# A change to a kernel

A Trainium2 kernel in raw Bass. Each change is traced through the code before it is run; then its result is given, and at the end why.

## The inputs

From the reference program:

~~~python
D_MODEL = 1024
BATCH = 1
SEQ = 512
DEPTH = 2
CHUNK = 64
Q_BLOCK = 128
N_MIXERS = 2
N_MLA_LAYERS = (DEPTH + 1) // 2
N_GDN_LAYERS = DEPTH // 2
MLA_HEADS = D_MODEL // 128
MLA_NOPE = 128
MLA_ROPE = 64
MLA_V = 128
MLA_Q_LORA = 3 * D_MODEL // 8
MLA_KV_LORA = D_MODEL // 4
ROPE_THETA = 10000.0
GDN_HEADS = D_MODEL // 128
GDN_DK = 128
GDN_DV = 128
GDN_CONV = 4
D_FF = 4 * D_MODEL
NORM_EPS = 1e-6
MAX_POS_OFFSET = 65536
kernel_name = 'hybrid_mla_gdn_sandwich_adaln'
~~~

The reference program's inputs, by name, type and shape:

~~~text
x: float32 [1, 512, 1024]
c: float32 [1, 1024]
positions: int32 [1, 512]
ada_w: float32 [2, 1024, 6144]
ada_b: float32 [2, 6144]
sandwich_g: float32 [2, 4, 1024]
mla_w_in: float32 [1, 1024, 704]
mla_q_norm_g: float32 [1, 384]
mla_kv_norm_g: float32 [1, 256]
mla_w_uq: float32 [1, 384, 1536]
mla_w_ukv: float32 [1, 256, 2048]
mla_w_o: float32 [1, 1024, 1024]
gdn_w_in: float32 [1, 1024, 4112]
gdn_conv_w: float32 [1, 4, 3072]
gdn_a_log: float32 [1, 8]
gdn_dt_bias: float32 [1, 8]
gdn_out_norm_g: float32 [1, 128]
gdn_w_o: float32 [1, 1024, 1024]
ffn_w1: float32 [2, 1024, 4096]
ffn_w2: float32 [2, 4096, 1024]
~~~

## The kernel

This version passes the check below. Parts that the changes do not touch are left out, as marked.

~~~python
from contextlib import ExitStack
import numpy as np
import concourse.bass as bass
from concourse import mybir
F32 = mybir.dt.float32
F32R = mybir.dt.float32r
I32 = mybir.dt.int32
ALU = mybir.AluOpType
ACT = mybir.ActivationFunctionType
AX = mybir.AxisListType
P = 128
D = 1024
SEQ = 512
KD = D // P
# ... lines 15 to 21 stand in the diff
NOPE = 128
KQ = Q_LORA // P
# ... lines 24 to 28 left out
QKV_W = 3 * D
ATT_SCALE = float((NOPE + ROPE) ** -0.5)
MASKED = -1e30
# ... lines 32 to 34 left out
V_CONV = V_SW + 64
N_VEC = V_CONV + 96
C_ID, C_TRI, C_MASK = 0, P, 2 * P
C_FREQ = C_MASK + LEVELS * P // 2
C_SIGN, C_EARLY, C_LATE = C_FREQ + 1, C_FREQ + 2, C_FREQ + 2 + P
N_CONST = C_LATE + P
def constants():
    out = np.zeros((P, N_CONST), np.float32)
    j, c = np.arange(P)[:, None], np.arange(P)[None, :]
# ... lines 44 to 50 stand in the diff
    freq = ROPE_THETA ** (-np.arange(half) / half)
    out[:, C_FREQ] = freq[np.arange(P) % half]
    out[:, C_SIGN] = np.where(np.arange(P) % ROPE < half, -1.0, 1.0)
# ... lines 54 to 61 left out
def build(nc, a, out):
# ... lines 63 to 67 left out
    with root:
        sems = {}
        def sem(name):
            if name not in sems:
                sems[name] = root.enter_context(nc.semaphore(name))
            return sems[name]
        def sb(stack, name, shape, dt=F32, side="left"):
            return stack.enter_context(nc.sbuf_tensor(name, shape, dt, side=side))
        bank = [root.enter_context(nc.psum_tensor(f"bank{i}", [P, 512], F32)) for i in range(8)]
# ... lines 77 to 82 left out
        const = sb(root, "const", [P, N_CONST])
# ... lines 84 to 89 left out
        ident = const[:, C_ID:C_ID + P]
        w_loaded = [sem("w_loaded0"), sem("w_loaded1")]
        w_hi_ready, w_lo_ready, tile_done = sem("w_hi_ready"), sem("w_lo_ready"), sem("tile_done")
        def load_weights(sp, n, src, g=0):
            if n >= 2:
                sp.wait_ge(w_lo_ready, n - 1 + 8 * g)
            at = 0
            for part in src if isinstance(src, list) else [src]:
                k, cols = part.shape[1:]
                dst = w_raw[n % 2][:, 0:size[n]].rearrange("p (k n) -> p k n", k=k)[:, :, at:at + cols]
# ... lines 100 to 106 left out
        def rest_weights(dve, n, g=0):
            dve.wait_ge(w_hi_ready, n + 1 + 8 * g)
            dve.tensor_tensor(w_lo[n % 2][:, 0:size[n]], w_raw[n % 2][:, 0:size[n]],
                              w_hi[n % 2][:, 0:size[n]].bitcast(F32), ALU.subtract).then_inc(w_lo_ready, 1)
# ... lines 111 to 119 left out
        def src_of(n):
            if n == N_UQ - 1:
                w, at = rows(a["mla_w_in"][0], KD), 256 * n
# ... lines 123 to 125 left out
            if n < N_UKV:
                w, at = rows(a["mla_w_uq"][0], KQ), 2 * (NOPE + ROPE) * (n - N_UQ)
# ... lines 128 to 135 left out
            if n < N_GWO:
                kind = (n - N_GDN) // 4
                at = 256 * ((n - N_GDN) % 4) + (D, 0, 2 * D, QKV_W + 2 * HEADS)[kind]
# ... lines 139 to 160 left out
        def load_ada(sp, m, g=0):
# ... lines 162 to 356 left out
        rope_t = [sb(low_stack, f"rope_t{i}", [P, SEQ], side="right") for i in range(2)]
# ... lines 358 to 515 left out
                def step(ins, n):
                    ins.then_inc(angle_step, 1)
                    dve.wait_ge(angle_step, n)
# ... lines 519 to 582 left out
        with nc.Block() as block:
# ... lines 584 to 631 left out
            def _(act):
                for n in range(N_UQ, N_WO):
                    round_weights(act, n + 1)
                    for i in range(2 if n < N_UKV else 8):
# ... lines 636 to 640 left out
                        else:
                            dst = v_tok[:, i - 4, 512 * (n - N_UKV):512 * (n - N_UKV + 1)]
# ... lines 643 to 660 left out
        with ExitStack() as st, nc.Block() as block:
# ... lines 662 to 665 left out
            inv_ready, prob_ready, turned, turned_copied = sem("inv_ready"), sem("prob_ready"), sem("turned"), sem("turned_copied")
# ... lines 667 to 763 left out
        def out_projection_parts(name, n0, s_hi, s_lo, ada_at, edge, s_ready=None):
# ... lines 765 to 833 left out
        def mlp(name, l, n0, f_hi, f_lo, with_ada):
# ... lines 835 to 838 left out
            relu = [sb(u_stack, f"{name}_relu{i}", [P, SEQ], side="right") for i in range(2)]
            usq = [sb(u_stack, f"{name}_usq{i}", [P, SEQ], side="right") for i in range(2)]
# ... lines 841 to 851 left out
            with nc.Block() as block:
# ... lines 853 to 927 left out
                def _(dve):
# ... lines 929 to 931 left out
                    def body(g, final):
                        for j in range(8):
# ... lines 934 to 947 left out
                            else:
                                for i in range(2):
# ... lines 950 to 952 left out
                                    dve.tensor_tensor(y[:, t - 8], y[:, t - 8], bank[4 + t % 2][:],
                                                      ALU.add).then_inc(y_added, 1)
# ... lines 955 to 958 left out
                            if not final or (j < 7 and n0 + 24 + j + 2 < N_END):
                                rest_weights(dve, n0 + j + 2, g)
                    groups(dve, body)
# ... lines 962 to 970 stand in the diff
            return v.unsqueeze(1).to_broadcast([P, TT, P])
        def over_cols(v):
            return v.unsqueeze(2).to_broadcast([P, TT, P])
        def halves(v, l, which):
            m = 1 << l
            return v.rearrange("p (b two m) -> p b two m", two=2, m=m)[:, :, which, :]
        def packed(v, l):
            return v.rearrange("p (b m) -> p b m", m=1 << l)
        def gdn(h_hi, h_lo):
            st = ExitStack()
            kt, ke, lt, inv_t, inv = (sb(st, v, [P, HEADS, SEQ]) for v in ("kt", "ke", "lt", "inv_t", "inv"))
            work = sb(st, "work", [P, 4, SEQ])
            state = sb(st, "state", [P, HEADS, P])
            v_conv = sb(st, "v_conv", [P, 2, SEQ])
            (g_, beta, g_cum, e_g, e_end, to_end, key_sq, key_ln, key_inv, g_key, kb_scale, ke_scale, q_eps, o_rms) = (
# ... lines 986 to 997 stand in the diff
            head_in = inv[:, 6, 320:336].rearrange("p (i h) -> p i h", h=HEADS)
            ba_f = inv[0:2 * HEADS, 7, :]
# ... lines 1000 to 1018 stand in the diff
                sem("scan_" + v) for v in ("o", "up", "state", "o_squared", "o_kept", "o_summed", "oz"))
            on_mean, on_root, on_inv, on_rows, on_scaled, on_hi, on_rest = (
                sem("on_" + v) for v in ("mean", "root", "inv", "rows", "scaled", "hi", "rest"))
# ... lines 1022 to 1028 left out
            def conv_dst(T):
                return kt[:, T] if T < FIRST_Q else q[:, T - FIRST_Q] if T < FIRST_V else v_conv[:, T % 2]
            def conv_tap(T, j):
                at = V_CONV + 24 * j + 8 * (1, 0, 2)[T // 8] + T % 8
# ... lines 1033 to 1038 stand in the diff
                    sp.dma_start(w_ba, rows(a["gdn_w_in"][0], KD)[:, :, QKV_W:QKV_W + 2 * HEADS]).then_inc(gate_in, 16)
                    for i, name in enumerate(("gdn_a_log", "gdn_dt_bias")):
                        sp.dma_start(head_in[:, i], a[name].to_broadcast([P, HEADS])).then_inc(gate_in, 16)
                    for n in (n0, n0 + 1):
                        load_weights(sp, n + 2, src_of(n + 2))
                    sp.wait_ge(x_new, 2 * KD)
# ... lines 1045 to 1061 stand in the diff
                    sp.dma_start(x[:].rearrange("p k t -> p (k t)"), x_kept).then_inc(x_back, 16)
                    op_sp(sp, 1)
                @block.tensor
                def _(pe):
                    def project(T, k):
                        if k == 0:
                            pe.wait_ge(w_lo_ready, n0 + T // 2 + 1)
                            if T - 2 >= FIRST_Z:
                                pe.wait_ge(z_done, T - 2 - FIRST_Z + 1)
# ... lines 1071 to 1078 left out
                    def sum_of(T):
                        pe.wait_ge(head_squared, T + 1)
                        if T == GROUP or T == FIRST_Q:
                            pe.wait_ge(norm_dve, 1 if T == GROUP else 5)
                        for t in range(TT):
                            at = 32 * (T // 8) + HEADS * t + T % 8
# ... lines 1085 to 1087 left out
                    def turn_k(h):
                        pe.wait_ge(conv_silu, h + 1)
                        pe.wait_ge(norm_dve, 4 if h < GROUP else 8)
                        pe.wait_ge(gate_step, 14)
                        pe.wait_ge(gate_act, 3)
                        if h:
                            pe.wait_ge(k_used, 2 * h)
                        for t in range(TT):
                            pe.transpose(row_bank[:, P * t:P * t + P], kb_scale[:, t, h:h + 1].to_broadcast([P, P]), ident)
                        for t in range(TT):
                            last = pe.transpose(k_bank[:, P * t:P * t + P], kt[:, h, P * t:P * t + P], ident)
# ... lines 1099 to 1118 stand in the diff
                            pe.wait_ge(v_scaled, h)
                        else:
                            pe.wait_ge(k_used, 2 * HEADS)
# ... lines 1122 to 1164 stand in the diff
                        if t == 1 and g == 0:
                            pe.wait_ge(v_scaled, HEADS)
# ... lines 1167 to 1172 left out
                    def new_values(t, g):
# ... lines 1174 to 1183 stand in the diff
                            r = work[:, g, P * i:P * i + P] if t else vb[:, h, 0:P]
                            last = pe.matmul(vn_bank[:, P * i:P * i + P], inv_t[:, h, P * t:P * t + P], r, start=True,
                                             stop=True)
                        last.then_inc(vn_ready, 1)
                    def outputs(t, g):
                        pe.wait_ge(vn_copied, 2 * t + g + 1)
# ... lines 1190 to 1196 stand in the diff
                            vn = work[:, 2 + g, P * i:P * i + P]
# ... lines 1198 to 1209 left out
                    def sum_outputs(t, g):
# ... lines 1211 to 1213 left out
                        for i, h in enumerate(heads_of(g)):
                            at = HEADS * t + h
# ... lines 1216 to 1228 left out
                    for T in range(2, SCAN_AT):
                        if 0 <= T - 3 < FIRST_V:
                            sum_of(T - 3)
                        if T == 6:
# ... lines 1233 to 1269 stand in the diff
                                last = pe.transpose(bank[2][:, 16 * t:16 * t + 16], ba_f[:, P * t:P * t + P],
                                                    ident[0:2 * HEADS, 0:2 * HEADS])
                            last.then_inc(gate_pe, 1)
                    def fill(s0, s1):
                        for s in range(s0, s1):
# ... lines 1275 to 1281 stand in the diff
                        if t:
# ... lines 1283 to 1310 left out
                    op_pe(pe)
# ... lines 1312 to 1340 stand in the diff
                        part = slice(0, P * (TT - 1))
                        pool.tensor_tensor(vb[:, h, part], vb[:, h, part], z[:, h, part], ALU.mult).then_inc(oz_ready, 1)
                    op_pool(pool)
                @block.scalar
                def _(act):
# ... lines 1346 to 1352 stand in the diff
                        act.wait_ge(conv_step, 3 * T + 3)
                        act.activation(conv_dst(T), conv_dst(T), ACT.Silu).then_inc(conv_silu, 1)
                    def square(T):
                        act.wait_ge(conv_silu, T + 1)
# ... lines 1357 to 1359 left out
                    def key_norm(g):
                        act.wait_ge(norm_dve, 4 * g + 1)
                        act.activation(group_of(key_ln, g), group_of(key_sq, g), ACT.Ln).then_inc(norm_act, 1)
                        act.wait_ge(norm_act, 2 * g + 1)
# ... lines 1364 to 1378 stand in the diff
                        act.activation(w_ba_hi[:], w_ba, ACT.Copy).then_inc(gate_act, 1)
# ... lines 1380 to 1450 left out
                def _(dve):
                    def step(ins, n):
                        ins.then_inc(gate_step, 1)
                        dve.wait_ge(gate_step, n)
# ... lines 1455 to 1457 left out
                    def convolve(T):
                        dve.wait_ge(conv_first, T + 1)
                        dst, ps = conv_dst(T), bank[T % 2]
                        for j in range(1, CONV):
                            if j > 1:
                                dve.wait_ge(conv_step, 3 * T + j - 1)
                            dve.scalar_tensor_tensor(dst[:, j:], ps[:, 0:SEQ - j], conv_tap(T, CONV - 1 - j), dst[:, j:],
                                                     ALU.mult, ALU.add).then_inc(conv_step, 1)
# ... lines 1466 to 1469 left out
                    def key_scales(g):
                        dve.wait_ge(norm_act, 2 * g + 2)
                        dve.wait_ge(gate_act, 9)
                        dve.scalar_tensor_tensor(group_of(g_key, g), group_of(key_ln, g), 0.5, group_of(g_cum, g),
                                                 ALU.mult, ALU.add).then_inc(norm_dve, 1)
# ... lines 1475 to 1478 left out
                    def scale_keys(h):
# ... lines 1480 to 1482 left out
                        dve.tensor_tensor(kb[:, h], kt[:, h], row_bank[:], ALU.mult).then_inc(k_used, 1)
                        dve.tensor_tensor(tiles4(ke[:, h]), tiles4(k_bank[:]), over_cols(ke_scale[:, :, h]),
                                          ALU.mult).then_inc(k_used, 1)
# ... lines 1486 to 1529 stand in the diff
                            step(dve.tensor_tensor(t_, ba[:, :, HEADS:], bias, ALU.add), 2)
                            step(dve.scalar_tensor_tensor(abs_, t_, -1.0, t_, ALU.mult, ALU.max), 3)
                            step(dve.tensor_scalar(t_, t_, 0.0, None, ALU.max), 4)
                        if T == 5:
                            dve.wait_ge(gate_pe, 3)
# ... lines 1535 to 1559 stand in the diff
                            step(dve.scalar_tensor_tensor(e_, u_, -1.0, e_, ALU.add, ALU.subtract), 6)
# ... lines 1561 to 1576 left out
                        if T == 18:
                            dve.wait_ge(head_summed, FIRST_V)
# ... lines 1579 to 1590 stand in the diff
                        last.then_inc(r_ready, 1)
                    def next_state(t, g):
                        dve.wait_ge(up_ready, 2 * t + g + 1)
                        if t == 0:
                            dve.tensor_copy(state[:, GROUP * g:GROUP * g + GROUP], tiles4(up_bank_[:])).then_inc(state_ready, 1)
# ... lines 1596 to 1610 left out
                    for g in range(2):
                        dve.wait_ge(o_squared, 6 + g + 1)
                        dve.wait_ge(z_done, HEADS)
                        part = (slice(None), slice(GROUP * g, GROUP * g + GROUP), slice(P * (TT - 1), SEQ))
# ... lines 1615 to 1635 left out
        def h_pair(name):
            st = ExitStack()
# ... lines 1638 to 1701 left out
~~~

## The check

Each version is built for the chip and then run in the instruction-level simulator with its race detector on. The run must end, and the outputs must be finite and agree with the reference within bounds. A version can fail by a data race, a semaphore race, a deadlock, NaN or inf, wrong values, a read of memory that it has not written, or a refusal by the build. The simulator fills memory that was never written with NaN and refuses most reads of bytes that still belong to an earlier tile.

## Change 1, to the kernel above

~~~diff
--- before.py
+++ after.py
@@ -15,7 +15,7 @@
 TT = SEQ // P
 HEADS = 8
 CHUNK = 64
-LEVELS = 7
+LEVELS = 3
 Q_LORA = 384
 KV_LORA = 256
 ROPE = 64
@@ -44,7 +44,7 @@
     out[:, C_ID:C_ID + P] = j == c
     out[:, C_TRI:C_TRI + P] = j <= c
     for l in range(LEVELS):
-        m = 1 << l
+        m = 16 << l
         block = np.arange(P // 2)[None, :] // m
         out[:, C_MASK + l * P // 2:C_MASK + (l + 1) * P // 2] = (j // (2 * m) == block) & (j // m % 2 == 1)
     half = ROPE // 2
@@ -962,9 +962,11 @@
             u_stack.close()
         N_TILES = 24
         FIRST_Q, FIRST_V, FIRST_Z = 8, 16, 24
-        UNITS = HEADS // 2
         GROUP = HEADS // 2
-        K_AT, GRAM_AT, V_AT, INV_AT, SCAN_AT = 8, 11, 19, 19, 26
+        K_AT, GRAM_AT, QUERY_AT, V_AT, SCAN_AT = 8, 9, 11, 19, 26
+        GATHER_AT, BLOCK_AT, LEVEL_AT = (12, 16), (14, 18), (18, 22)
+        BLOCK, PITCH = 16, 17 * 16
+        PARKED = (0, 1, 4, 5)
         def tiles4(v):
             return v.rearrange("p (t c) -> p t c", t=TT)
         def over_tiles(v):
@@ -986,12 +988,17 @@
                 sb(st, v, [P, TT, HEADS]) for v in (
                     "g_", "beta", "g_cum", "e_g", "e_end", "to_end", "key_sq", "key_ln", "key_inv", "g_key", "kb_scale",
                     "ke_scale", "q_eps", "o_rms"))
+            y16 = sb(st, "y16", [P, PITCH])
+            small = state[:].rearrange("p h c -> p (h c)")
+            u16, tmp16, t16 = small[:, 0:PITCH], small[:, PITCH:PITCH + 512], small[:, PITCH + 512:PITCH + 576]
             w_ba_hi = sb(st, "w_ba_hi", [P, KD, 2 * HEADS], F32R)
             w_ba_lo = sb(st, "w_ba_lo", [P, KD, 2 * HEADS], F32R)
             kb, q, aq, vb, z = x, y, kt, lt, inv
             o_hi, o_lo = h_hi, h_lo
             x_kept = nc.dram_tensor("x_kept", (P, KD * SEQ), F32, kind="Internal").ap()
             v_kept = nc.dram_tensor("v_kept", (HEADS, P, SEQ), F32, kind="Internal").ap()
+            u_kept = nc.dram_tensor("u_kept", (2, 8, 4 * TT, BLOCK * BLOCK), F32, kind="Internal").ap()
+            y_kept = nc.dram_tensor("y_kept", (2, 2, 8, 4 * TT, BLOCK * BLOCK), F32, kind="Internal").ap()
             hf, xr = [lt[:, i] for i in range(2)], [lt[:, 2 + i] for i in range(2)]
             t_, abs_, e_, u_, ln_ = (inv[:, 6, 32 * i:32 * i + 32].rearrange("p (t h) -> p t h", h=HEADS) for i in range(5))
             ba = inv[:, 6, 256:320].rearrange("p (t h) -> p t h", h=2 * HEADS)
@@ -1000,19 +1007,22 @@
             w_ba = inv[:, 5, 0:KD * 2 * HEADS].rearrange("p (k n) -> p k n", n=2 * HEADS)
             k_bank, row_bank, norm_bank = bank[2], bank[3], bank[7]
             grow_bank, kk_bank, qk_bank = bank[4], bank[5], bank[6]
-            w_bank, step_bank, step_t_bank = bank[4], bank[5], bank[6]
+            w_bank, step_bank, step_t_bank = bank[4], bank[5], bank[3]
             ks_bank, vn_bank, up_bank_, o_bank = bank[2], bank[3], bank[4], (bank[5], bank[6])
             gate_in, gate_step, gate_act, gate_pe = sem("gate_in"), sem("gate_step"), sem("gate_act"), sem("gate_pe")
             conv_first, conv_step, conv_silu = sem("conv_first"), sem("conv_step"), sem("conv_silu")
             head_squared, head_summed = sem("head_squared"), sem("head_summed")
             norm_dve, norm_act = sem("norm_dve"), sem("norm_act")
             k_turned, k_used = sem("k_turned"), sem("k_used")
-            gram, diff, gram_exp, masked, q_decayed, gram_out = (
-                sem("gram_" + v) for v in ("ready", "diff", "exp", "masked", "q_decayed", "out"))
+            gram, diff, gram_exp, masked, q_decayed, lt_ready, qk_ready, aq_ready = (
+                sem("gram_" + v) for v in ("ready", "diff", "exp", "masked", "q_decayed", "lt", "qk", "aq"))
+            blocks_out, blocks_in, back_out, y_init, block_step, block_done = (
+                sem("block_" + v) for v in ("out", "in", "back_out", "init", "step", "done"))
+            blocks_back = [sem(f"block_back{i}") for i in range(2)]
             v_turned_, v_scaled, x_out = (sem("v_" + v) for v in ("tok", "scaled", "x_out"))
             v_out, v_back = ([sem(f"v_{v}{i}") for i in range(2)] for v in ("out", "back"))
-            inv_set, work_zero, w_ready, w_masked, step_ready, stepped = (
-                sem("inv_" + v) for v in ("set", "zero", "w_ready", "w_masked", "step_ready", "stepped"))
+            inv_zero, work_zero, w_ready, w_masked, step_ready, stepped = (
+                sem("inv_" + v) for v in ("zeroed", "work_zero", "w_ready", "w_masked", "step_ready", "stepped"))
             z_done, ks_ready, r_ready, vn_ready, vn_copied = (
                 sem("scan_" + v) for v in ("z_done", "ks", "r", "vn", "vn_copied"))
             o_ready, up_ready, state_ready, o_squared, o_kept, o_summed, oz_ready = (
@@ -1033,6 +1043,13 @@
                 return vec[:, at:at + 1]
             def heads_of(g):
                 return range(GROUP * g, GROUP * g + GROUP)
+            def diagonal(v, g, b):
+                return v[BLOCK * b:BLOCK * b + BLOCK, GROUP * g:GROUP * g + GROUP, :].rearrange(
+                    "p h (t c) -> p (h t) c", c=P)[:, :, BLOCK * b:BLOCK * b + BLOCK]
+            def square_of(v, m, i, j):
+                v = v.rearrange("p (b s) -> p b s", s=2 * m * (BLOCK + 1))
+                at = BLOCK * i + j
+                return v[:, :, at:at + BLOCK * m].rearrange("p b (i w) -> p b i w", w=BLOCK)[:, :, :, 0:m]
             with nc.Block() as block:
                 @block.sync
                 def _(sp):
@@ -1045,17 +1062,40 @@
                     sp.dma_start(x_kept, x[:].rearrange("p k t -> p (k t)")).then_inc(x_out, 16)
                     for T in range(1, 2 * 16 - 2):
                         h = T + 1 - V_AT
-                        if 0 <= h < HEADS - 1:
+                        if h in PARKED:
                             sp.wait_ge(v_scaled, h + 1)
                             sp.dma_start(v_kept[h], v_conv[:, h % 2]).then_inc(v_out[h % 2], 16)
+                        if T in GATHER_AT:
+                            g = GATHER_AT.index(T)
+                            sp.wait_ge(lt_ready, GROUP * g + GROUP)
+                            for b in range(8):
+                                sp.dma_start(u_kept[g, b].rearrange("n (j i) -> j n i", i=BLOCK), diagonal(lt, g, b)).then_inc(
+                                    blocks_out, 16)
+                            sp.wait_ge(blocks_out, 16 * 8 * (g + 1))
+                            if g:
+                                sp.wait_ge(block_done, 2)
+                            sp.dma_start(u16[:, 0:BLOCK * BLOCK], u_kept[g].rearrange("b n s -> (b n) s")).then_inc(blocks_in, 16)
+                        if T in BLOCK_AT:
+                            g = BLOCK_AT.index(T)
+                            for i, v in enumerate((y16, u16)):
+                                sp.wait_ge(block_done, 2 * g + i + 1)
+                                sp.dma_start(y_kept[g, i].rearrange("b n s -> (b n) s"), v[:, 0:BLOCK * BLOCK]).then_inc(
+                                    back_out, 16)
+                            sp.wait_ge(back_out, 32 * (g + 1))
+                            sp.wait_ge(inv_zero, 2 * (g + 1))
+                            for b in range(8):
+                                for i, v in enumerate((inv_t, inv)):
+                                    sp.dma_start(diagonal(v, g, b), y_kept[g, i, b].rearrange("n (j i) -> j n i", i=BLOCK)).then_inc(
+                                        blocks_back[g], 16)
                         if T % 2 and n0 + (T + 3) // 2 < N_GWO:
                             n = n0 + (T + 3) // 2
                             load_weights(sp, n + 2, src_of(n + 2))
-                        if T == 25:
-                            for h in range(HEADS - 1):
-                                sp.wait_ge(w_ready, UNITS * 6 + h // 2 + 1)
-                                sp.wait_ge(v_out[h % 2], 16 * (h // 2 + 1))
-                                sp.dma_start(vb[:, h], v_kept[h]).then_inc(v_back[h // GROUP], 16)
+                        if T in (LEVEL_AT[0] + 3, LEVEL_AT[1] + 3):
+                            g = (T - LEVEL_AT[0]) // 4
+                            for i in range(2):
+                                sp.wait_ge(w_ready, 6 * g + 5)
+                                sp.wait_ge(v_out[i], 16 * (g + 1))
+                                sp.dma_start(vb[:, GROUP * g + i], v_kept[GROUP * g + i]).then_inc(v_back[g], 16)
                     load_weights(sp, N_GWO + 2, src_of(N_GWO + 2))
                     sp.wait_ge(x_out, 16)
                     sp.wait_ge(ks_ready, 6)
@@ -1099,20 +1139,24 @@
                         last.then_inc(k_turned, 1)
                     def gram_of(h):
                         pe.wait_ge(k_used, 2 * h + 1)
-                        pe.wait_ge(conv_silu, FIRST_Q + h + 1)
                         if h:
-                            pe.wait_ge(gram_exp, 2 * h)
-                            pe.wait_ge(gram_out, 2 * h)
+                            pe.wait_ge(gram_exp, 2 * h - 1)
+                            pe.wait_ge(lt_ready, h)
                         for t in range(TT):
                             last = pe.transpose(grow_bank[:, P * t:P * t + P], g_cum[:, t, h:h + 1].to_broadcast([P, P]), ident)
                         last.then_inc(gram, 1)
                         for t in range(TT):
                             tok = slice(P * t, P * t + P)
-                            pe.matmul(kk_bank[:, tok], kt[:, h, tok], kb[:, h, tok], start=True, stop=True)
+                            last = pe.matmul(kk_bank[:, tok], kt[:, h, tok], kb[:, h, tok], start=True, stop=True)
+                        last.then_inc(gram, 1)
+                    def query_of(h):
+                        pe.wait_ge(conv_silu, FIRST_Q + h + 1)
+                        if h:
+                            pe.wait_ge(aq_ready, h)
                         for t in range(TT):
                             tok = slice(P * t, P * t + P)
                             last = pe.matmul(qk_bank[:, tok], kt[:, h, tok], q[:, h, tok], start=True, stop=True)
-                        last.then_inc(gram, 1)
+                        last.then_inc(qk_ready, 1)
                     def turn_v(h):
                         pe.wait_ge(conv_silu, FIRST_V + h + 1)
                         if h:
@@ -1122,43 +1166,44 @@
                         for t in range(TT):
                             last = pe.transpose(k_bank[:, P * t:P * t + P], v_conv[:, h % 2, P * t:P * t + P], ident)
                         last.then_inc(v_turned_, 1)
-                    def off_blocks(l, u):
-                        at = UNITS * l + u
+                    def off_blocks(s, u):
+                        g, l, at = s // 3, 4 + s % 3, 2 * s + u
                         if at:
                             pe.wait_ge(w_masked, at)
                         else:
                             pe.wait_ge(gram_exp, 2 * HEADS)
-                            pe.wait_ge(inv_set, 2 * HEADS)
-                        if l:
-                            pe.wait_ge(stepped, at - UNITS + 1)
+                        if s % 3:
+                            pe.wait_ge(stepped, at - 1)
                         else:
-                            pe.wait_ge(gram_out, 2 * (2 * u + 2))
+                            pe.wait_ge(blocks_back[g], 16 * 16)
                         for i in range(2):
+                            h = GROUP * g + 2 * u + i
                             for t in range(TT):
                                 half = P // 2 * (TT * i + t)
                                 tok = slice(P * t, P * t + P)
-                                last = pe.matmul(packed(w_bank[:, half:half + P // 2], l), lt[:, 2 * u + i, tok],
-                                                 halves(inv[:, 2 * u + i, tok], l, 0), start=True, stop=True)
+                                last = pe.matmul(packed(w_bank[:, half:half + P // 2], l), lt[:, h, tok],
+                                                 halves(inv[:, h, tok], l, 0), start=True, stop=True)
                         last.then_inc(w_ready, 1)
-                    def step_blocks(l, u):
-                        at = UNITS * l + u
+                    def step_blocks(s, u):
+                        g, l, at = s // 3, 4 + s % 3, 2 * s + u
                         pe.wait_ge(w_masked, at + 1)
-                        if u < 2:
-                            pe.wait_ge(work_zero, 2 * l + u + 1)
+                        pe.wait_ge(work_zero, at + 1)
                         if at:
                             pe.wait_ge(stepped, at)
                         else:
-                            pe.wait_ge(gram_out, 2 * HEADS)
+                            pe.wait_ge(lt_ready, HEADS)
+                            pe.wait_ge(k_used, 2 * HEADS)
                         for i in range(2):
+                            h = GROUP * g + 2 * u + i
                             for t in range(TT):
                                 half = P // 2 * (TT * i + t)
                                 tok = slice(P * t, P * t + P)
-                                w = work[:, 2 * (u % 2) + i, tok]
+                                w = work[:, 2 * u + i, tok]
                                 if l < 6:
-                                    pe.matmul(packed(step_bank[:, half:half + P // 2], l), inv_t[:, 2 * u + i, tok],
+                                    pe.matmul(packed(step_bank[:, half:half + P // 2], l), inv_t[:, h, tok],
                                               halves(w, l, 0), start=True, stop=True)
                                 last = pe.matmul(packed(step_t_bank[:, half:half + P // 2], l), w,
-                                                 halves(inv_t[:, 2 * u + i, tok], l, 1), start=True, stop=True)
+                                                 halves(inv_t[:, h, tok], l, 1), start=True, stop=True)
                         last.then_inc(step_ready, 1)
                     def state_keys(t, g):
                         pe.wait_ge(state_ready, 2 * (t - 1) + g + 1)
@@ -1174,10 +1219,9 @@
                         if t:
                             pe.wait_ge(r_ready, 2 * (t - 1) + g + 1)
                         else:
-                            pe.wait_ge(stepped, UNITS * 6 + 2 * g + 2)
-                            pe.wait_ge(v_back[g], 16 * (4 if g == 0 else 3))
-                            if g:
-                                pe.wait_ge(v_scaled, HEADS)
+                            pe.wait_ge(stepped, 12)
+                            pe.wait_ge(v_back[g], 32)
+                            pe.wait_ge(v_scaled, HEADS)
                         if 2 * t + g:
                             pe.wait_ge(vn_copied, 2 * t + g)
                         for i, h in enumerate(heads_of(g)):
@@ -1190,7 +1234,7 @@
                         if t:
                             pe.wait_ge(o_kept, 2 * (t - 1) + g + 1)
                         else:
-                            pe.wait_ge(stepped, UNITS * 7)
+                            pe.wait_ge(aq_ready, HEADS)
                             pe.wait_ge(q_decayed, HEADS)
                         tok = slice(P * t, P * t + P)
                         for i, h in enumerate(heads_of(g)):
@@ -1233,37 +1277,34 @@
                             pe.wait_ge(gate_step, 12)
                             pe.matmul(bank[3][:, 0:32], const[:, C_TRI:C_TRI + P], flat32(g_[:]), start=True, stop=True)
                             pe.matmul(bank[3][:, 32:64], ones[:], flat32(g_[:]), start=True, stop=True).then_inc(gate_pe, 1)
-                        l = T - INV_AT
+                        at = -1
+                        for g in range(2):
+                            if LEVEL_AT[g] <= T < LEVEL_AT[g] + 3:
+                                at = 3 * g + T - LEVEL_AT[g]
                         project(T, 0)
                         if 0 <= T - V_AT:
                             turn_v(T - V_AT)
-                        if l >= 0:
-                            off_blocks(l, 0)
+                        if at >= 0:
+                            off_blocks(at, 0)
                         project(T, 1)
                         if 0 <= T - K_AT < HEADS:
                             turn_k(T - K_AT)
-                        if l > 0:
-                            step_blocks(l - 1, 3)
                         project(T, 2)
-                        if l >= 0:
-                            off_blocks(l, 1)
+                        if at >= 0:
+                            off_blocks(at, 1)
                         project(T, 3)
                         if 0 <= T - GRAM_AT < HEADS:
                             gram_of(T - GRAM_AT)
-                        if l >= 0:
-                            step_blocks(l, 0)
+                        if at >= 0:
+                            step_blocks(at, 0)
                         project(T, 4)
-                        if l >= 0:
-                            off_blocks(l, 2)
                         project(T, 5)
-                        if l >= 0:
-                            step_blocks(l, 1)
+                        if 0 <= T - QUERY_AT < HEADS:
+                            query_of(T - QUERY_AT)
+                        if at >= 0:
+                            step_blocks(at, 1)
                         project(T, 6)
-                        if l >= 0:
-                            off_blocks(l, 3)
                         project(T, 7)
-                        if l >= 0:
-                            step_blocks(l, 2)
                         if T == 2:
                             pe.wait_ge(gate_act, 2)
                             for t in range(TT):
@@ -1275,7 +1316,6 @@
                             project(SCAN_AT + s // KD, s % KD)
                     fill(0, 1)
                     turn_v(HEADS - 1)
-                    step_blocks(6, 3)
                     fill(1, 3)
                     for t in range(TT):
                         s = 12 * t
@@ -1312,29 +1352,44 @@
                 @block.gpsimd
                 def _(pool):
                     edge_pool(pool, 1, hf)
-                    for h in range(HEADS):
-                        pool.tensor_copy(tiles4(inv_t[:, h]), over_tiles(ident)).then_inc(inv_set, 1)
+                    def first_y():
+                        pool.memset(y16[:], 0.0).then_inc(y_init, 1)
+                        pool.wait_ge(y_init, 3 if filled else 1)
+                        pool.memset(y16[:, 0:PITCH:BLOCK + 1], 1.0).then_inc(y_init, 1)
+                    filled = False
+                    first_y()
                     pool.wait_ge(gate_step, 15)
                     pool.wait_ge(gate_act, 9)
-                    for h in range(HEADS):
-                        pool.tensor_copy(tiles4(inv[:, h]), over_tiles(ident)).then_inc(inv_set, 1)
-                    for h in range(HEADS):
-                        d = tiles4(work[:, h % 2])
-                        pool.wait_ge(diff, h + 1)
-                        pool.affine_select(d, d, pattern=[[0, TT], [1, P]], compare_op=ALU.is_ge, fill=MASKED, base=0,
-                                           channel_multiplier=-1).then_inc(masked, 1)
-                        pool.wait_ge(gram_exp, 2 * h + 1)
-                        pool.wait_ge(gram, 2 * h + 2)
-                        pool.tensor_tensor(q[:, h], q[:, h], work[:, 2 + h % 2], ALU.mult).then_inc(q_decayed, 1)
-                    pool.wait_ge(gram_out, 2 * HEADS)
-                    pool.wait_ge(q_decayed, HEADS)
-                    for b in range(2):
-                        pool.memset(work[:, 2 * b:2 * b + 2], 0.0).then_inc(work_zero, 1)
-                    for l in range(1, 7):
-                        for b in range(2):
-                            pool.wait_ge(step_ready, UNITS * (l - 1) + 2 + b + 1)
-                            w = halves(work[:, 2 * b:2 * b + 2].rearrange("p i c -> p (i c)"), l, 1)
-                            pool.memset(w, 0.0).then_inc(work_zero, 1)
+                    for T in range(GRAM_AT, 26):
+                        h = T - GRAM_AT
+                        if h < HEADS:
+                            d = tiles4(inv[:, h])
+                            pool.wait_ge(diff, h + 1)
+                            pool.affine_select(d, d, pattern=[[0, TT], [1, P]], compare_op=ALU.is_ge, fill=MASKED, base=0,
+                                               channel_multiplier=-1).then_inc(masked, 1)
+                        h = T - QUERY_AT
+                        if 0 <= h < HEADS:
+                            pool.wait_ge(gram_exp, 2 * h + 1)
+                            pool.wait_ge(qk_ready, h + 1)
+                            pool.tensor_tensor(q[:, h], q[:, h], inv_t[:, h], ALU.mult).then_inc(q_decayed, 1)
+                        if T in (BLOCK_AT[0] + 1, BLOCK_AT[1] + 1):
+                            g = (T - BLOCK_AT[0]) // (BLOCK_AT[1] - BLOCK_AT[0])
+                            pool.wait_ge(q_decayed, GROUP * (g + 1))
+                            pool.memset(inv_t[:, GROUP * g:GROUP * g + GROUP], 0.0).then_inc(inv_zero, 1)
+                            pool.wait_ge(aq_ready, GROUP * (g + 1))
+                            pool.memset(inv[:, GROUP * g:GROUP * g + GROUP], 0.0).then_inc(inv_zero, 1)
+                            if g == 0:
+                                pool.wait_ge(back_out, 32)
+                                filled = True
+                                first_y()
+                        for g in range(2):
+                            if LEVEL_AT[g] - 1 <= T < LEVEL_AT[g] + 2:
+                                at = 3 * g + T - LEVEL_AT[g] + 1
+                                for u in range(2):
+                                    if at:
+                                        pool.wait_ge(step_ready, 2 * (at - 1) + u + 1)
+                                    w = halves(work[:, 2 * u:2 * u + 2].rearrange("p i c -> p (i c)"), 4 + at % 3, 1)
+                                    pool.memset(w, 0.0).then_inc(work_zero, 1)
                     for h in range(HEADS):
                         pool.wait_ge(z_done, h + 1)
                         pool.wait_ge(o_kept, 4 + h // GROUP + 1)
@@ -1346,7 +1401,11 @@
                     def first_tap(T):
                         act.wait_ge(tile_done, tile0 + T + 1)
                         if T >= FIRST_V + 2:
-                            act.wait_ge(v_out[T % 2], 16 * ((T - FIRST_V) // 2))
+                            h = T - FIRST_V - 2
+                            if h in PARKED:
+                                act.wait_ge(v_out[h % 2], 16 * (PARKED.index(h) // 2 + 1))
+                            else:
+                                act.wait_ge(v_turned_, h + 1)
                         act.activation(conv_dst(T), bank[T % 2][:], ACT.Identity, scale=conv_tap(T, CONV - 1)).then_inc(
                             conv_first, 1)
                     def silu(T):
@@ -1364,15 +1423,13 @@
                         act.activation(group_of(key_inv, g), group_of(key_ln, g), ACT.Exp, scale=-0.5).then_inc(norm_act, 1)
                     def decays(h):
                         act.wait_ge(diff, h + 1)
-                        if h >= 2:
-                            act.wait_ge(q_decayed, h - 1)
-                        act.activation(work[:, 2 + h % 2], grow_bank[:], ACT.Exp).then_inc(gram_exp, 1)
+                        act.activation(inv_t[:, h], grow_bank[:], ACT.Exp).then_inc(gram_exp, 1)
                         act.wait_ge(masked, h + 1)
-                        act.activation(work[:, h % 2], work[:, h % 2], ACT.Exp).then_inc(gram_exp, 1)
+                        act.activation(inv[:, h], inv[:, h], ACT.Exp).then_inc(gram_exp, 1)
                     def silu_z(h):
                         T = FIRST_Z + h
                         act.wait_ge(tile_done, tile0 + T + 1)
-                        act.wait_ge(w_ready, UNITS * 6 + h // 2 + 1)
+                        act.wait_ge(w_ready, 6 * (h // GROUP) + 6)
                         act.activation(z[:, h], bank[T % 2][:], ACT.Silu).then_inc(z_done, 1)
                     def round_ba():
                         act.wait_ge(gate_in, 48)
@@ -1486,44 +1543,85 @@
                     def differences(h):
                         dve.wait_ge(gram, 2 * h + 1)
                         dve.wait_ge(norm_dve, 2 if h < GROUP else 6)
-                        dve.tensor_tensor(tiles4(work[:, h % 2]), tiles4(grow_bank[:]), over_cols(g_key[:, :, h]),
+                        dve.tensor_tensor(tiles4(inv[:, h]), tiles4(grow_bank[:]), over_cols(g_key[:, :, h]),
                                           ALU.subtract).then_inc(diff, 1)
-                    def decayed(h):
+                    def decayed_keys(h):
                         dve.wait_ge(gram_exp, 2 * h + 2)
                         dve.wait_ge(gram, 2 * h + 2)
-                        dve.tensor_tensor(lt[:, h], work[:, h % 2], kk_bank[:], ALU.mult).then_inc(gram_out, 1)
-                        dve.tensor_tensor(aq[:, h], work[:, h % 2], qk_bank[:], ALU.mult).then_inc(gram_out, 1)
+                        dve.tensor_tensor(lt[:, h], inv[:, h], kk_bank[:], ALU.mult).then_inc(lt_ready, 1)
+                    def decayed_queries(h):
+                        dve.wait_ge(qk_ready, h + 1)
+                        dve.tensor_tensor(aq[:, h], inv[:, h], qk_bank[:], ALU.mult).then_inc(aq_ready, 1)
+                    def invert_blocks(g):
+                        base = 19 * g
+                        done = [base]
+                        def step(ins):
+                            ins.then_inc(block_step, 1)
+                            done[0] += 1
+                            dve.wait_ge(block_step, done[0])
+                        dve.wait_ge(blocks_in, 16 * (g + 1))
+                        dve.wait_ge(y_init, 2 * g + 2)
+                        y, u = y16[:], u16
+                        step(dve.tensor_copy(square_of(y, 1, 0, 1), square_of(u, 1, 0, 1)))
+                        prod2 = t16[:, 0:16].rearrange("p (b i j) -> p b i j", b=4, i=2)
+                        more2 = t16[:, 16:32].rearrange("p (b i j) -> p b i j", b=4, i=2)
+                        for left, right, out in ((square_of(u, 2, 0, 2), square_of(y, 2, 2, 2), prod2),
+                                                 (square_of(y, 2, 0, 0), prod2, square_of(y, 2, 0, 2))):
+                            a_, b_ = ([left[:, :, :, k:k + 1].to_broadcast([P, 4, 2, 2]),
+                                       right[:, :, k:k + 1, :].to_broadcast([P, 4, 2, 2])] for k in range(2))
+                            step(dve.tensor_tensor(tmp16[:, 0:16].rearrange("p (b i j) -> p b i j", b=4, i=2), *a_, ALU.mult))
+                            step(dve.tensor_tensor(more2, *b_, ALU.mult))
+                            step(dve.tensor_tensor(out, tmp16[:, 0:16].rearrange("p (b i j) -> p b i j", b=4, i=2), more2, ALU.add))
+                        for m in (4, 8):
+                            nb = BLOCK // (2 * m)
+                            prod = t16[:, 0:nb * m * m].rearrange("p (b i j) -> p b i j", b=nb, i=m)
+                            for left, right, out in ((square_of(u, m, 0, m), square_of(y, m, m, m), prod),
+                                                     (square_of(y, m, 0, 0), prod, square_of(y, m, 0, m))):
+                                for b in range(nb):
+                                    t = tmp16[:, m * m * m * b:m * m * m * (b + 1)].rearrange("p (i j k) -> p i j k", i=m, j=m)
+                                    step(dve.tensor_tensor(t, left[:, b].unsqueeze(2).to_broadcast([P, m, m, m]),
+                                                           right[:, b].rearrange("p k j -> p j k").unsqueeze(1).to_broadcast(
+                                                               [P, m, m, m]), ALU.mult))
+                                    step(dve.reduce_sum(out[:, b], t, AX.X))
+                        flat = y[:, 0:BLOCK * BLOCK].rearrange("p (j i) -> p j i", i=BLOCK)
+                        turned = u[:, 0:BLOCK * BLOCK].rearrange("p (i j) -> p j i", i=BLOCK)
+                        dve.tensor_copy(turned, flat).then_inc(block_done, 2)
                     def scale_values(h):
                         dve.wait_ge(v_turned_, h + 1)
-                        dst = v_conv[:, h % 2] if h < HEADS - 1 else vb[:, h]
-                        if h == HEADS - 1:
-                            dve.wait_ge(w_ready, UNITS * 7)
+                        dst = v_conv[:, h % 2] if h in PARKED else vb[:, h]
+                        if h not in PARKED:
+                            dve.wait_ge(w_ready, 6 * (h // GROUP) + 6)
                         dve.tensor_tensor(tiles4(dst), tiles4(k_bank[:]), over_cols(beta[:, :, h]), ALU.mult).then_inc(v_scaled, 1)
-                    def mask_off(l, u):
-                        at = UNITS * l + u
+                    def mask_off(s, u):
+                        l, at = 4 + s % 3, 2 * s + u
                         dve.wait_ge(w_ready, at + 1)
-                        if l == 0 and u < 2:
-                            dve.wait_ge(work_zero, u + 1)
-                        if at >= 2:
+                        if s:
                             dve.wait_ge(step_ready, at - 1)
                         m = 1 << l
                         half = P // 2
-                        w = work[:, 2 * (u % 2):2 * (u % 2) + 2].rearrange("p i (t b two m) -> p (i t) b two m", t=TT, two=2, m=m)
-                        mask = const[:, C_MASK + half * l:C_MASK + half * l + half].rearrange("p (b m) -> p b m", m=m)
+                        w = work[:, 2 * u:2 * u + 2].rearrange("p i (t b two m) -> p (i t) b two m", t=TT, two=2, m=m)
+                        mask = const[:, C_MASK + half * (l - 4):C_MASK + half * (l - 3)].rearrange("p (b m) -> p b m", m=m)
                         dve.tensor_tensor(w[:, :, :, 0, :], w_bank[:].rearrange("p (i b m) -> p i b m", i=8, m=m),
                                           mask.unsqueeze(1).to_broadcast([P, 8, half // m, m]), ALU.mult).then_inc(w_masked, 1)
-                    def add_steps(l, u):
-                        dve.wait_ge(step_ready, UNITS * l + u + 1)
+                    def add_steps(s, u):
+                        g, l = s // 3, 4 + s % 3
+                        dve.wait_ge(step_ready, 2 * s + u + 1)
+                        h = GROUP * g + 2 * u
                         if l < 6:
-                            part = halves(inv[:, 2 * u:2 * u + 2].rearrange("p i c -> p (i c)"), l, 0)
+                            part = halves(inv[:, h:h + 2].rearrange("p i c -> p (i c)"), l, 0)
                             dve.tensor_tensor(part, part, packed(step_bank[:], l), ALU.add)
-                        part = halves(inv_t[:, 2 * u:2 * u + 2].rearrange("p i c -> p (i c)"), l, 1)
+                        part = halves(inv_t[:, h:h + 2].rearrange("p i c -> p (i c)"), l, 1)
                         dve.tensor_tensor(part, part, packed(step_t_bank[:], l), ALU.add).then_inc(stepped, 1)
                     edge_dve(dve, 1, (0, 5), (1, 0), hf, xr, h_hi, h_lo, n0 + 1, rest_ba)
                     for T in range(FIRST_Z + 1):
-                        l = T + 1 - INV_AT
+                        at = -1
+                        for g in range(2):
+                            if LEVEL_AT[g] <= T + 1 < LEVEL_AT[g] + 3:
+                                at = 3 * g + T + 1 - LEVEL_AT[g]
                         if 0 <= T - GRAM_AT < HEADS:
-                            decayed(T - GRAM_AT)
+                            decayed_keys(T - GRAM_AT)
+                        if 0 <= T - QUERY_AT < HEADS:
+                            decayed_queries(T - QUERY_AT)
                         if T == 2:
                             dve.wait_ge(gate_act, 3)
                             bias = head_in[:, 1:2].to_broadcast([P, TT, HEADS])
@@ -1535,25 +1633,22 @@
                             step(dve.tensor_copy(flat32(g_cum[:]), bank[3][:, 0:32]), 13)
                             step(dve.tensor_copy(flat32(e_end[:]), bank[3][:, 32:64]), 14)
                             step(dve.tensor_tensor(to_end[:], e_end[:], g_cum[:], ALU.subtract), 15)
-                        if l < 0:
-                            convolve(T)
-                            if T % 2:
-                                rest_weights(dve, n0 + T // 2 + 2)
-                        if l >= 0:
+                        if 0 <= T + 1 - V_AT:
                             scale_values(T + 1 - V_AT)
-                            mask_off(l, 0)
-                            if l:
-                                add_steps(l - 1, 3)
-                            mask_off(l, 1)
-                            add_steps(l, 0)
+                        if at < 0:
                             if T < FIRST_Z:
                                 convolve(T)
-                            mask_off(l, 2)
-                            add_steps(l, 1)
-                            mask_off(l, 3)
-                            add_steps(l, 2)
-                            if T % 2:
-                                rest_weights(dve, n0 + T // 2 + 2)
+                        else:
+                            mask_off(at, 0)
+                            mask_off(at, 1)
+                            if T < FIRST_Z:
+                                convolve(T)
+                            add_steps(at, 0)
+                            add_steps(at, 1)
+                        if T % 2:
+                            rest_weights(dve, n0 + T // 2 + 2)
+                        if T in BLOCK_AT:
+                            invert_blocks(BLOCK_AT.index(T))
                         if T == 3:
                             dve.wait_ge(gate_act, 5)
                             step(dve.tensor_scalar(u_, e_, 1.0, None, ALU.add), 5)
@@ -1579,12 +1674,11 @@
                             dve.tensor_scalar(flat32(q_eps[:]), norm_bank[:, 32:64], P * EPS, P * EPS * EPS, ALU.mult,
                                               ALU.add).then_inc(norm_dve, 1)
                     scale_values(HEADS - 1)
-                    add_steps(6, 3)
                     rest_weights(dve, n0 + 14)
                     def residual(t, g):
                         dve.wait_ge(ks_ready, 2 * (t - 1) + g + 1)
                         if t == 1:
-                            dve.wait_ge(v_back[g], 16 * (4 if g == 0 else 3))
+                            dve.wait_ge(v_back[g], 32)
                         for i, h in enumerate(heads_of(g)):
                             last = dve.scalar_tensor_tensor(work[:, g, P * i:P * i + P], ks_bank[:, P * i:P * i + P],
                                                             e_g[:, t, h:h + 1], vb[:, h, P * t:P * t + P], ALU.mult, ALU.add)
~~~

### Trace

1. Hunks in order.
- Constants: `LEVELS` 7 to 3, masks start at m = 16.
- Schedule: `GRAM_AT` 9, new `QUERY_AT` 11, `GATHER_AT`, `BLOCK_AT`, `LEVEL_AT`, `PARKED`; `UNITS` and `INV_AT` go.
- Buffers: `y16` [P,272]; `u16`, `tmp16`, `t16` inside `state`; DRAM `u_kept`, `y_kept`; `step_t_bank` becomes bank 3; new semaphores.
- Sync: diagonal gather and return, parked heads only. Tensor: split gram and query, 3 levels per group of 4 heads. Pool: decays in `inv`/`inv_t`, zeroing, `y16` set-up. Scalar: tap and decay waits. Vector: `invert_blocks`, masks, scaling, order.

2. Space and slices. `state` has 1024 columns; 272 + 512 + 64 = 848 fit. `y16` adds 1088 bytes while `const` loses 4·64·4 = 1024, net 64. The full total cannot be formed. In `square_of`, s = 34, 68, 136, 272 gives 8, 4, 2, 1 blocks; the furthest slice is m = 8 at (8,8), 136 + 128 = 264, inside 272. `t16` needs at most 64 columns and `tmp16` 512. The reads of `u16` name only matrix elements, all below 256, which the `blocks_in` DMA writes.

3. Is the algebra right? `lt[j,i]` is kept for i >= j, and `u_kept` stores j·16+i. The old scheme adds without sign, so Y = (I−U)^-1. m = 1: y01 = u01. m = 2, 4, 8: `prod` = U·Y(m,m), then Y(0,0)·prod. The k reduction reads left as [i,·,k] and right as [·,j,k]. Y goes to `inv_t`, its transpose (`"p (i j) -> p j i"`) to `inv`, matching the old roles. The stride-17 memset gives 16 ones at 0..255. Operand ranks are partition plus three free dims, as `mask_off` already uses. Levels 4, 5, 6 read masks 0, 1, 2 through `half * (l - 4)`. The values agree.

4. Step counts. 1 + 6 + 8 (m = 4: 2 products, 2 blocks, 2 ops) + 4 = 19, equal to `base = 19 * g`. `block_done` rises by 2 on the transposing copy, and sync waits 2g+1, 2g+2. The Trainium skill describes compute semaphores as incremented by 1. Does an increment of 2 break something? Its one writer passes both thresholds with one completed instruction, so the ordering is sound; acceptance by the builder remains a small risk.

5. DMA layout. `diagonal` merges h (stride 512) and t (stride 128) cleanly, partitions lead on the SBUF side, and runs are 64 bytes. 16×16×16 matches the DRAM view. Reading DRAM follows `blocks_out` 128 (then 256), and `back_out` 32 (then 64); each batch ends in a wait before the next, so no partial counts mix. `blocks_back[g]` gets 16 DMAs and is awaited at 256.

6. `y16`/`u16` reuse. Pool waits `back_out` 32, then `y_init` reaches 3 and 4; vector waits 4 for g = 1. `filled` is read late, so the second call waits 3. Sync refills `u16` only after its own `back_out` 32. `next_state` overwrites `state` after `up_ready`, behind `stepped` 12, hence behind `blocks_back[1]` and `back_out` 64.

7. Gram and query. `gram_of(h)` waits `gram_exp` 2h−1, the last read of bank 4, since `decays` waits `diff`; `lt_ready` h frees bank 5. `query_of(h)` waits `aq_ready` h for bank 6. `aq[:,h]` overwrites `kt[:,h]` after `qk_ready`, which follows the kk matmuls on the in-order tensor queue. Could pool overwrite `q[:,h]` before the scalar engine squares it, now that decays come earlier? Tensor iteration T = 11+h first runs `sum_of(8+h)`, waiting `head_squared` 9+h, and then `query_of`; `qk_ready` therefore covers it.

8. Decays in `inv`/`inv_t`. The old pool gate waits preceded writes to `inv`. Vector's writes now follow `key_scales`, which waits `gate_act` 9; its own gate work precedes in queue, and each `step` there waits for its own `gate_step` increment. Call sites of `differences` are left out. Pool zeroes `inv_t` after `q_decayed` 4 or 8 and `inv` after `aq_ready` 4 or 8; sync waits `inv_zero` 2 or 4 before writing diagonals.

9. Level loop. s = 0: `off_blocks` waits `blocks_back[0]`, and `step_blocks` waits `lt_ready` 8 and `k_used` 16, which frees banks 5 and 3. A middle trip, s = 3, u = 0, at = 6: `w_masked` 6 frees bank 4, `mask_off` waits `step_ready` 5, the last read of `work[0:2]`; pool waits the same 5 before zeroing the other half. Last, s = 5, u = 1, at = 11: `stepped` reaches 12. Level 4 at s = 3 fills half 0 by vector and half 1 by pool, so no stale part stays. Zero against the next mask: pool's memset feeds `work_zero`, `step_blocks`, `step_ready`, then vector.

10. Values. Head 0: scaled in `v_conv`, `v_out[0]` 16, returned at sync T = 21 after `w_ready` 5, the last `lt` read of heads 0 and 1. Head 2: `vb` written after `w_ready` 6, and tile 20 waits `v_turned_` 3. Head 4: `v_out[0]` 32 with `PARKED.index(4)//2+1` = 2; returned after `w_ready` 11. Heads 6 and 7 wait 12. `v_back[g]` 32 is two DMAs. `z` uses 6 and 12, the last `inv` reads.

11. Deadlock at T = 14/15: sync waits `inv_zero` 2; pool T = 15 needs `query_of(4)` and `diff` 7, which need tensor T = 15, whose weights are already loaded (n0+7 at sync T = 7). Pool raises `inv_zero` before waiting `back_out`. Around T = 18: vector T = 17 masks feed tensor T = 18; `query_of(7)` waits `aq_ready` 7, done at vector T = 17's start; `step_blocks(0,1)` follows. Sync T = 18 parks head 0 before waiting `block_done` 3, so tile 18's tap gets its buffer. Pool T = 19 supplies `inv_zero` 4 after step_ready 1 and 2. At vector T = 20, `scale_values(2)` needs `w_ready` 6 and `turn_v(2)`; tensor T = 21 reaches it because tile 19 is convolved. No cycle appears.

12. Scan. `new_values` at t = 0 waits `stepped` 12, freeing banks 3 and 4; `outputs` comes after `vn_copied`, so bank 5 is free too, and `aq_ready` 8 frees bank 6. `v_scaled` 8 frees bank 2.

13. Weighing. No printed line gives a fault. The riskiest access is pool's write of `q[:, h]`, closed by `pool.wait_ge(qk_ready, h + 1)` behind `sum_of`. Left-out call sites, the increment of 2 and 64 extra bytes leave residual doubt. A pass is forecast.

Verdict before the run: it passes the check (chance of passing: 80 in 100).

### Result

The version passed the check. It also gave the right result on a Trainium2 chip.

## Why change 1 passed

A near version deadlocked:

~~~text
DeadlockException: Deadlock detected!
simulate(): machine quiescent with 56 timeline(s) still parked — deadlock:
  core 0 I-5728: parked on SemWait { wait: SyncWait { sync_type: semaphore, id: 211, ant_name: Some("block_done"), wait_mode: sem_ge_imm, wait_value: Some(3), wait_reg: None }, receive_overhead_ns: 0 }
  core 0 I-6800: parked on SemWait { wait: SyncWait { sync_type: semaphore, id: 226, ant_name: Some("inv_stepped"), wait_mode: sem_ge_imm, wait_value: Some(3), wait_reg: None }, receive_overhead_ns: 29 }
[cut]
~~~

From that version to this one:

~~~diff
--- before.py
+++ after.py
@@ -1062,4 +1062,8 @@
                     sp.dma_start(x_kept, x[:].rearrange("p k t -> p (k t)")).then_inc(x_out, 16)
                     for T in range(1, 2 * 16 - 2):
+                        h = T + 1 - V_AT
+                        if h in PARKED:
+                            sp.wait_ge(v_scaled, h + 1)
+                            sp.dma_start(v_kept[h], v_conv[:, h % 2]).then_inc(v_out[h % 2], 16)
                         if T in GATHER_AT:
                             g = GATHER_AT.index(T)
@@ -1084,8 +1088,4 @@
                                     sp.dma_start(diagonal(v, g, b), y_kept[g, i, b].rearrange("n (j i) -> j n i", i=BLOCK)).then_inc(
                                         blocks_back[g], 16)
-                        h = T + 1 - V_AT
-                        if h in PARKED:
-                            sp.wait_ge(v_scaled, h + 1)
-                            sp.dma_start(v_kept[h], v_conv[:, h % 2]).then_inc(v_out[h % 2], 16)
                         if T % 2 and n0 + (T + 3) // 2 < N_GWO:
                             n = n0 + (T + 3) // 2
@@ -1554,5 +1554,5 @@
                         dve.tensor_tensor(aq[:, h], inv[:, h], qk_bank[:], ALU.mult).then_inc(aq_ready, 1)
                     def invert_blocks(g):
-                        base = 20 * g
+                        base = 19 * g
                         done = [base]
                         def step(ins):
~~~

The tightest place is the sync queue at T = 18, which is both a parking trip (h = 0) and `BLOCK_AT[1]`. This version runs `sp.dma_start(v_kept[h], v_conv[:, h % 2]).then_inc(v_out[h % 2], 16)` before `sp.wait_ge(block_done, 2 * g + i + 1)`.

The near version had them the other way round. Sync then waited for `block_done` 3, which comes from `invert_blocks(1)`. Vector reaches that only after `convolve(18)`, which needs `first_tap(18)`. The tap waits for `v_out[0]` 16, and that DMA stood behind the parked sync wait. The message names `block_done` 3. Its `inv_stepped` 3 is likely the tensor wait in `step_blocks(1, 1)`: `add_steps(1, 0)`, its supplier, follows `convolve(18)` on vector.

`base = 20 * g` is a second fault, masked in that run. The first inversion makes 1 + 6 + 8 + 4 = 19 increments. The second would wait for 21 after its first step brought the count to 20. With only the parking lines moved, it would still hang (not run). The rule is in the code: a queue cannot pass a wait whose supplier needs that queue's later instruction.

The trace in hindsight. The forecast was right. Step 11 decided it: "Sync T = 18 parks head 0 before waiting `block_done` 3". Step 4's sum of 19 closes the other near fault. One detail of step 2 is false: the furthest slice in `square_of` is not m = 8 at (8,8), which ends at 264. A slice at (m,m) of the last block ends at 272 − m, so the one for m = 2 ends at 270 and the one for m = 4 at 268. All stay inside 272, so the conclusion stands. Step 13 ranked the pool write of `q[:, h]` as riskiest; its ordering holds (tile 8 + h, `head_squared` 9 + h), but the near run points to step 11's place. The pass settles the doubts over space and over `then_inc(block_done, 2)`: the Trainium skill gives compute increments as 1, yet build, simulator and chip run accepted 2. Steps 8 and 11 lean partly on left-out lines: the call sites of `differences`, and how `project` frees its bank.

To carry over. When DMA hand-offs for several pipelines share one in-order queue, take each trip where two of them meet and check that no wait precedes a transfer that the wait's supplier needs. For a hard-coded semaphore base in a repeated routine, count the increments of one full run.
